# A change to a kernel

A Trainium2 kernel in Tile. Each change is traced through the code before it is run; then its result is given, and at the end why.

## The inputs

From the reference program:

~~~python
D_MODEL = 1024
BATCH = 1
SEQ = 128
DEPTH = 1
DEC_BATCH = 1
DEC_SEQ = 512
PAST_LEN = 128
GRID_W = 64
N_DIR = 2
D_LRU = 1024
LRU_HEADS = 16
LRU_BLOCK = D_LRU // LRU_HEADS
CONV_W = 4
LRU_C = 8.0
D_S5 = 512
S5_GROUP = 16
S5_GROUPS = D_S5 // S5_GROUP
S5_STATE = 64
D_FF = 2816
EPS = 1e-6
kernel_name = "hybrid_rglru_s5_diffusion_step"
~~~

The reference program's inputs, by name, type and shape:

~~~text
x_prompt: float32 [1, 128, 1024]
x_sample: float32 [1, 512, 1024]
c: float32 [1, 1024]
state_lru: float32 [1, 1, 2, 1024]
state_s5_re: float32 [1, 1, 2, 32, 64]
state_s5_im: float32 [1, 1, 2, 32, 64]
c_ctx: float32 [1024]
w_mod: float32 [1, 1024, 6144]
b_mod: float32 [1, 6144]
g_pre_mix: float32 [1, 1024]
g_post_mix: float32 [1, 1024]
g_pre_ffn: float32 [1, 1024]
g_post_ffn: float32 [1, 1024]
w_in: float32 [1, 1024, 2560]
conv_w: float32 [1, 4, 1024]
conv_b: float32 [1, 1024]
lru_w_r: float32 [1, 2, 16, 64, 64]
lru_b_r: float32 [1, 2, 1024]
lru_w_i: float32 [1, 2, 16, 64, 64]
lru_b_i: float32 [1, 2, 1024]
lru_lambda: float32 [1, 2, 1024]
s5_a_re: float32 [1, 2, 32, 64]
s5_a_im: float32 [1, 2, 32, 64]
s5_log_dt: float32 [1, 2, 32]
s5_b_re: float32 [1, 2, 32, 64, 16]
s5_b_im: float32 [1, 2, 32, 64, 16]
s5_c_re: float32 [1, 2, 32, 16, 64]
s5_c_im: float32 [1, 2, 32, 16, 64]
s5_d: float32 [1, 512]
s5_w_glu: float32 [1, 512, 512]
s5_b_glu: float32 [1, 512]
w_proj_lru: float32 [1, 1024, 1024]
w_proj_s5: float32 [1, 512, 1024]
w_gate: float32 [1, 1024, 2048]
b_gate: float32 [1, 2048]
w_out: float32 [1, 1024, 1024]
w_ff_in: float32 [1, 1024, 5632]
w_ff_out: float32 [1, 2816, 1024]
~~~

## The kernel

This version passes the check below. Parts that the changes do not touch are left out, as marked.

~~~python
import math
from collections import deque
from contextlib import ExitStack
import concourse.bass as bass
import concourse.tile as tile
from concourse import mybir
from concourse.masks import make_identity
from concourse._compat import with_exitstack
F32 = mybir.dt.float32
F32R = mybir.dt.float32r
AF = mybir.ActivationFunctionType
ALU = mybir.AluOpType
# ... lines 13 to 16 left out
NP = 128
NS = 512
T = NP + NS
HT = T // 2
TW = 648
TS = T + 2
# ... lines 23 to 33 left out
def hybrid_step_kernel(ctx: ExitStack, tc: tile.TileContext, A, y_prompt, y_sample, o_lru, o_re, o_im):
    nc = tc.nc
    PE, ACT, DVE, POOL, SP = nc.tensor, nc.scalar, nc.vector, nc.gpsimd, nc.sync
    ctx.enter_context(tc.manual_schedule())
    cp = ctx.enter_context(tc.tile_pool(name="const", bufs=1, side="left"))
    wp = ctx.enter_context(tc.tile_pool(name="weights", bufs=3, side="left"))
    hp = ctx.enter_context(tc.tile_pool(name="hn", bufs=2, side="left"))
    tp = ctx.enter_context(tc.tile_pool(name="tok", bufs=20, side="left"))
    psm = tc.tile_pool(name="ps", bufs=4, space=PSUM)
    ps = psm.__enter__()
    dp = ctx.enter_context(tc.tile_pool(name="dram", bufs=1, space=DRAM))
    def tt(out, a, b, op, eng=None):
        (eng or DVE).tensor_tensor(out=out, in0=a, in1=b, op=op)
    def act(out, in_, func, **kw):
        ACT.activation(out=out, in_=in_, func=func, **kw)
# ... lines 49 to 51 left out
        return ps.tile([128, 1024], F32, tag="q", name=name)
    def ttile(name, shape=(128, TW), dt=F32, pool=None):
        return (pool or tp).tile(list(shape), dt, tag="t", name=name)
# ... lines 55 to 75 left out
    POOL.memset(halfpi, math.pi / 2)
# ... lines 77 to 81 left out
    def keep_busy(n, src=None):
        q = psq("busy")
        src = ident if src is None else src
# ... lines 85 to 88 left out
    def unit(src, shape, split=True):
        units.append({"src": src, "shape": list(shape), "split": split})
        return len(units) - 1
    def fetch_to(n):
        while state["fetched"] < min(n, state["cap"]):
            u = units[state["fetched"]]
            pool, tag, bufs = u.get("rawpool", (wp, "raw", 4))
            u["raw"] = pool.tile(u["shape"], F32, tag=tag, bufs=bufs, name="raw")
            SP.dma_start(out=u["raw"], in_=u["src"])
            state["fetched"] += 1
    def split_next(eng=None, lo_eng=None, late=None):
        while state["split"] < len(units):
            i = state["split"]
            u = units[i]
            state["split"] += 1
            if not u["split"]:
                continue
            fetch_to(i + 1)
            pool, bufs = u.get("pool", (wp, 3))
            u["hi"] = pool.tile(u["shape"], F32R, tag="wh", bufs=bufs, name="wh")
            u["lo"] = pool.tile(u["shape"], F32R, tag="wl", bufs=bufs, name="wl")
            if eng is None:
                act(u["hi"], u["raw"], AF.Copy)
            else:
                eng.tensor_copy(out=u["hi"], in_=u["raw"])
            if late is None:
                tt(u["lo"], u["raw"], u["hi"], ALU.subtract, lo_eng)
            else:
                late.append(lambda: tt(u["lo"], u["raw"], u["hi"], ALU.subtract))
            fetch_to(i + 5)
            return True
        return False
    def use(i, ahead=2, eng=None):
        while True:
            done = [j for j in range(state["split"], len(units)) if units[j]["split"]]
            nxt = done[0] if done else len(units)
            n_ahead = sum(units[j]["split"] for j in range(i + 1, nxt))
            if nxt > i and (n_ahead >= ahead or not done):
                break
            split_next(eng)
        return units[i]["hi"], units[i]["lo"]
    def split_act(hi, lo, src, hi_eng="act", lo_eng=None):
        if hi_eng == "act":
            act(hi, src, AF.Copy)
        else:
            hi_eng.tensor_copy(out=hi, in_=src)
        tt(lo, src, hi, ALU.subtract, lo_eng)
    def mtile(q, w, x, ks, first=True, last=True, halves=(0, 1), ht=HT):
        n = len(ks)
        for a, k in enumerate(ks):
            wh, wl = w[a]
            xh, xl = x[k]
            for b, (ww, xx) in enumerate(((wh, xh), (wh, xl), (wl, xh))):
                for h in halves:
                    e = xx.shape[-1] if h else ht
                    mm(q[:, 512 - ht + h * ht:512 - ht + e], ww, xx[:, h * ht:e],
                       first and a == 0 and b == 0, last and a == n - 1 and b == 2)
    def wblocks(i, n=KD, c0=0, ahead=2, eng=None):
        hi, lo = use(i, ahead, eng)
        return [(hi[:, k, c0:c0 + 128], lo[:, k, c0:c0 + 128]) for k in range(n)]
    def colmajor(w, c0, n=128):
        return w[:, c0:c0 + n].rearrange("(k p) c -> p k c", p=128)
    w_in, w_gate, w_mod = A["w_in"][0], A["w_gate"][0], A["w_mod"][0]
    w_plru, w_ps5, w_out = A["w_proj_lru"][0], A["w_proj_s5"][0], A["w_out"][0]
    w_ffi, w_ffo, w_glu = A["w_ff_in"][0], A["w_ff_out"][0], A["s5_w_glu"][0]
    U_XS = [unit(colmajor(w_in, 2048 + m * 128), (128, KD, 128)) for m in range(4)]
    U_G, U_MOD = [], {1: [], 2: []}
    def mod_units(g, k):
        for a in range(2):
            c0 = g * 2048 + a * 1024
            U_MOD[g].append(unit(w_mod[k * 128:(k + 1) * 128, c0:c0 + 1024], (128, 1024), split=False))
    GO = [m for m in range(16) if m != 7] + [7]
    for m in range(15):
        U_G.append(unit(colmajor(w_gate, GO[m] * 128), (128, KD, 128)))
        if 6 <= m < 14:
            mod_units(1, m - 6)
    U_XA, U_GA = [], []
    U_GLU = None
    for c in range(0, 8, 2):
        for j in range(2):
            U_XA.append(unit(colmajor(w_in, (c + j) * 128), (128, KD, 128)))
        for j in range(2):
            U_GA.append(unit(colmajor(w_in, 1024 + (c + j) * 128), (128, KD, 128)))
            if c + j == 1:
# ... lines 173 to 186 stand in the diff
            U_PL[part, m] = unit(colmajor(w_plru, m * 128), (128, KD, 128))
        elif part == "a":
            U_PL[part, m] = unit(w_plru[0:KP * 128, m * 128:(m + 1) * 128].rearrange("(k p) c -> p k c", p=128),
                                 (128, KP, 128))
        else:
            U_PL[part, m] = unit(w_plru[KP * 128:, 0:NP1 * 128].rearrange("(k p) c -> p k c", p=128),
                                 (128, KD - KP, NP1 * 128))
    U_FI = []
    for m in range(KFF):
        U_FI.append([unit(colmajor(w_ffi, c), (128, KD, 128), split=m < 3) for c in (m * 128, DFF + m * 128)])
    U_FO = [[unit(w_ffo[b * 256:(b + 1) * 256, h * 512:(h + 1) * 512].rearrange("(k p) c -> p k c", p=128),
                  (128, 2, 512)) for b in range(KFF // 2)] for h in range(2)]
    s5p = tc.tile_pool(name="s5", bufs=1, side="right")
    s5 = s5p.__enter__()
    stp = tc.tile_pool(name="start", bufs=1, side="right")
    st = stp.__enter__()
    crow = ttile("crow")[0:16, 0:128]
    SP.dma_start(out=crow[0:8], in_=A["c_ctx"].rearrange("(k p) -> k p", p=128))
    SP.dma_start(out=crow[8:16], in_=A["c"][0].rearrange("(k p) -> k p", p=128))
    lr = st.tile([64, N5], F32, name="lr")
    li = st.tile([64, N5], F32, name="li")
    ldt = st.tile([64, 1], F32, name="ldt")
    ACT.dma_start(out=ldt, in_=A["s5_log_dt"][0].rearrange("d (g o) -> (d g) o", o=1))
    ACT.dma_start(out=lr, in_=A["s5_a_re"][0].rearrange("d g p -> (d g) p"))
    ACT.dma_start(out=li, in_=A["s5_a_im"][0].rearrange("d g p -> (d g) p"))
    def htile(name, dt, n):
        return hp.tile([128, KD * TS], dt, tag="H", name=name)[:, 0:n]
    xall = htile("xall", F32, 5 * D).rearrange("p (i c) -> p i c", i=5)
    ball = htile("ball", F32, 5 * D)
    br = ball[0:64, 0:3072].rearrange("p (a b) -> p a b", a=3)
    for i in range(5):
        SP.dma_start(out=xall[:, i], in_=A["x_prompt"][0] if i == 0 else A["x_sample"][0, (i - 1) * 128:i * 128, :])
    def b_load():
        for i, nm in enumerate(("s5_b_re", "s5_b_im", "s5_b_re")):
            ACT.dma_start(out=br[:, i, :], in_=A[nm][0].rearrange("d g p h -> (d g) (p h)"))
    rows = ttile("rows")
    vrow, h0row, srow, brow = rows[:, 0:128], rows[0:64, 128:256], rows[0:16, 256:384], rows[0:56, 384:512]
    POOL.dma_start(out=brow[0:48], in_=A["b_mod"][0].rearrange("(k p) -> k p", p=128))
    POOL.dma_start(out=brow[48:56], in_=A["g_pre_mix"][0].rearrange("(k p) -> k p", p=128))
    VOFF = {}
    off = 0
    DVE.memset(vrow, 0.0)
    for name, n in (("g_pre_ffn", 8), ("conv_w", 32), ("conv_b", 8), ("s5_d", 4),
                    ("s5_b_glu", 4), ("b_gate", 16), ("lru_b_r", 16), ("lru_b_i", 16), ("lru_lambda", 16)):
        src = A[name][0]
        if len(src.shape) == 2:
            src = src.rearrange("a (k p) -> (a k) p", p=128)
        else:
            src = src.rearrange("(k p) -> k p", p=128)
        POOL.dma_start(out=vrow[off:off + n], in_=src)
        VOFF[name] = off
        off += n
    POOL.dma_start(out=srow, in_=A["state_lru"][0, 0].rearrange("d (k p) -> (d k) p", p=128))
    POOL.dma_start(out=h0row[0:32], in_=A["state_s5_re"][0, 0].rearrange("d (g a) p -> (d g) (a p)", a=2))
    POOL.dma_start(out=h0row[32:64], in_=A["state_s5_im"][0, 0].rearrange("d (g a) p -> (d g) (a p)", a=2))
    wm, wmg = {}, []
    def wm_load(a, k, tag):
        if tag == "gp1":
            if not wmg:
                wmg.append(s5.tile([128, 4, 1024], F32, tag="gp1", name="wmg"))
            t = wmg[0][:, k % 4]
        else:
            t = wp.tile([128, 1024], F32, tag=tag, bufs=4 if tag == "raw" else 3, name="wm")
        SP.dma_start(out=t, in_=w_mod[k * 128:(k + 1) * 128, a * 1024:(a + 1) * 1024])
        wm[a, k] = t
    for k, tag in enumerate(("raw", "raw", "wh", "wl", "wh", "wl", "wh", "wl")):
        wm_load(1, k, tag)
    fetch_to(2)
    cst = cp.tile([128, KD, 32], F32, name="cst")
    DVE.memset(cst, 0.0)
    ct_ = ttile("ctanh")[0:16, 0:128]
    act(ct_, crow, AF.Tanh, scale=0.5)
    DVE.scalar_tensor_tensor(out=ct_, in0=ct_, scalar=1.0, in1=crow, op0=ALU.add, op1=ALU.mult)
    q = psq("q_c")
    transpose(q[:, 0:16], ct_)
    DVE.tensor_scalar(out=cst[:, :, 0:2], in0=q[:, 0:16].rearrange("p (s k) -> p k s", s=2), scalar1=0.5,
                      scalar2=None, op0=ALU.mult)
    dt = st.tile([64, 1], F32, name="dt")
    act(dt, ldt, AF.Exp)
    rr = st.tile([64, 12, N5], F32, name="rr")
# ... lines 267 to 275 left out
    def b_layout(i):
# ... lines 277 to 280 left out
        late_b.append(lambda d: act(B2[i][d], qv[:, d], AF.Copy) if i else DVE.tensor_copy(out=B2[i][d], in_=qv[:, d]))
# ... lines 282 to 351 left out
    POOL.memset(BB[:, 64], 0.0)
# ... lines 353 to 355 left out
        Gt.append(s5.tile([128, 2, 16, 8, H5], F32, tag=f"gp{d}", name=f"Gt{d}"))
# ... lines 357 to 396 left out
        bg.append((1.2, lambda d=d: bn_make(d)))
        bg.append((2.1, lambda d=d: cmul(d, gslot(d, 0), bn[d], FST[:, 0, 64:96], FX)))
# ... lines 399 to 422 left out
    def mod0_done(a, q, fill=None):
        row = ttile("mrow")[:, 0:256]
        act(row, q[:, 0:256], AF.Copy)
# ... lines 426 to 436 left out
    def mod_step(g, k, w):
        if k == 0:
            mq[g] = psq("q_m")
        for j in range(4):
            mm(mq[g][32 * j:32 * j + 32, 0:512], cst[:, k, :],
               w[j // 2][:, (j % 2) * 512:(j % 2) * 512 + 512], k == 0, k == KD - 1)
# ... lines 443 to 453 left out
    def mod_row(g):
        row = ttile("mrow")[:, 0:512]
        act(row, mq[g][:, 0:512], AF.Copy)
        return row
    def mod_done(g, pre=None, row=None):
        row = mod_row(g) if row is None else row
# ... lines 460 to 472 left out
    def mod_raw(g, k):
        fetch_to(U_MOD[g][2 * k + 1] + 1)
        return [units[U_MOD[g][2 * k + a]]["raw"] for a in range(2)]
    def vec_columns():
# ... lines 477 to 481 left out
        act(V, q[:, 0:128], AF.Copy)
        act(h0, q[:, 128:144], AF.Copy)
        act(bmt, q[:, 144:200], AF.Copy)
        act(s0, q[:, 512:576].rearrange("p (a b) -> p a b", a=2), AF.Copy)
# ... lines 486 to 494 left out
    for k in range(KD + 1):
        if k < KD:
# ... lines 497 to 500 left out
            if k in (4, 6):
                DVE.tensor_copy(out=t[:, 0:T], in_=q[:, 0:T])
            else:
                act(t[:, 0:T], q[:, 0:T], AF.Copy)
# ... lines 505 to 514 left out
    split_next(late=late)
# ... lines 516 to 535 left out
    def hn_make(k):
        t = xnT[k]
        seg = ((0, NP), (NP, T))
        for s, (a, b) in enumerate(seg):
            act(hnh[:, k, a:b], t[:, a:b], AF.Copy, scale=sc[:, 0, k, s:s + 1])
# ... lines 541 to 546 left out
    split_next()
# ... lines 548 to 581 left out
    def c_tables():
        for i, dst in enumerate((P0, Q0)):
            q = psq("q_cc")
            for o in range(8):
                transpose(q[:, o * 128:(o + 1) * 128], cr[:, o, i:i + 2, :])
            dv = dst.rearrange("p g h -> p (g h)")
            if i == 0:
                act(dv[0:64], q[0:64], AF.Copy)
                act(dv[64:128], q[64:128], AF.Copy, scale=-1.0)
            else:
                act(dv, q, AF.Copy)
    Ud = dp.tile([G5, H5, 8, NCH], F32, name="Ud")
    U = [ttile(f"U{i}") for i in range(4)]
    def Ug(g):
        return U[g // 8][:, (g % 8) * NCH:(g % 8 + 1) * NCH]
    def shift(q, bias=None, eng=None):
        b = cp.tile([128, 2], F32, tag="shift", bufs=2, name="shift")
        if eng is DVE:
            DVE.tensor_copy(out=b, in_=q[:, 832:834])
        elif bias is None:
            act(b, q[:, 832:834], AF.Copy)
        else:
            act(b, q[:, 832:834], AF.Identity, bias=bias)
        return b
    def seg_act(out, q, func, b):
        for s, (lo_, hi_) in enumerate(((0, NP), (NP, T))):
            act(out[:, lo_:hi_], q[:, 192 + lo_:192 + hi_], func, bias=b[:, s:s + 1])
    def xs_out(m, q):
        xu = ttile("xu")
        v = xu.rearrange("p (j c) -> p j c", c=NCH)
        DVE.memset(v[:, :, 16:17], 0.0)
        b = shift(q)
        act(v[:, :, 0:16], q[:, 192:320].rearrange("p (c j) -> p j c", j=8), AF.Identity, bias=b[:, 0:1])
        DVE.tensor_scalar(out=v[:, :, 17:81], in0=q[:, 320:832].rearrange("p (j c) -> p j c", j=8),
                          scalar1=b[:, 1:2], scalar2=None, op0=ALU.add)
        SP.dma_start(out=Ud[8 * m:8 * m + 8].rearrange("g h j c -> (g h) (j c)"), in_=xu)
    def u_load(m):
        for j in range(8):
            SP.dma_start(out=U[m][16 * j:16 * j + 16].rearrange("h (g c) -> h g c", c=NCH),
                         in_=Ud[8 * m:8 * m + 8, :, j, :].rearrange("g h c -> h g c"))
    xq = [psq(f"q_xs{m}") for m in range(2)]
    qm = psq("q_m")
    for k in range(KD):
        for m in range(2):
            w = [(units[U_XS[m]]["hi"][:, k], units[U_XS[m]]["lo"][:, k])]
            mtile(xq[m], w, hn, [k], first=k == 0, last=k == KD - 1, halves=(0,))
        mod0_step(0, k, qm)
        if k == 3:
            w2 = wblocks(U_XS[2], ahead=0)
            bg_run(5.4)
    mod0_done(0, qm)
    for i, nm in enumerate(("s5_c_re", "s5_c_im", "s5_c_re")):
        SP.dma_start(out=cr[:, :, i, :], in_=A[nm][0].rearrange("d (o g) h p -> (g h) (d o) p", g=8))
    shv = mod0[:, 0]
    DVE.tensor_copy(out=hnh[:, :, T:TS], in_=shv)
    tt(hnl[:, :, T:TS], shv, hnh[:, :, T:TS], ALU.subtract)
    xq.append(psq("q_xs2"))
    mtile(xq[2], w2, hn, range(KD), halves=(0,))
    softplus_exp()
    bg_run(4)
    for m in range(2):
        mtile(xq[m], wblocks(U_XS[m], ahead=0), hn, range(KD), halves=(1,))
        if m == 0:
            split_next()
        bg_run(2.4 + 1.0 * m)
        if m:
            u_load(m - 1)
        xs_out(m, xq[m])
    mtile(xq[2], w2, hn, range(KD), halves=(1,))
    w = wblocks(U_XS[3])
    bg_run(2.4)
    u_load(1)
    xs_out(2, xq[2])
    q = psq("q_xs")
    mtile(q, w, hn, range(KD))
    bg_run(6.6)
    u_load(2)
    xs_out(3, q)
    c_tables()
    stp.__exit__(None, None, None)
    fp = tc.tile_pool(name="scan", bufs=1, side="right")
# ... lines 663 to 671 stand in the diff
            ACT.dma_start(out=gd[GO[m]], in_=g[:, 0:T])
        return g[:, 0:T]
    def state_stage(d):
        bmt = {}
        def prep(p):
            q = psq("q_bt")
            for e in range(2):
                for ri in range(2):
                    transpose(q[:, (e * 2 + ri) * 128:(e * 2 + ri + 1) * 128],
                              Gt[d][:, ri, 2 * p + e].rearrange("p j h -> p (j h)"))
            b = ttile("bmt")
            act(b[:, 0:512], q[:, 0:512], AF.Copy)
            bmt[p] = b
        prep(0)
        yield
        prep(1)
        for lo_, n in ((0, 6), (6, 6), (12, 4)):
            q = psq("q_s")
            for gp in range(lo_, lo_ + n):
                p, e = divmod(gp, 2)
                for ri in range(2):
                    for a in range(2):
                        o = (e * 2 + ri) * 128 + a * 64
                        c = ri * 512 + (gp - lo_) * NCH
                        mm(q[64 * a:64 * a + 64, c:c + NCH], bmt[p][:, o:o + 64], Ug(2 * gp + a), True, True)
                if e and p < 6:
                    prep(p + 2)
            bg_run(2.6 if n == 6 else 1.6)
            src = q.rearrange("p (r c) -> p r c", r=2)[:, :, 0:n * NCH].rearrange("p r (g c) -> p r g c", c=NCH)
            dst = F[:, :, 16 * d + lo_:16 * d + lo_ + n]
            if d == 0:
                DVE.tensor_copy(out=dst[:, 0, :, 1:82], in_=src[:, 0])
                act(dst[:, 1, :, 1:82], src[:, 1], AF.Copy)
            else:
                for r in range(2):
                    for a, b, o in ((0, 16, 1), (17, 81, 18)):
                        dv, sv = dst[:, r, :, o:o + b - a], src[:, r, :, a:b][:, :, ::-1]
                        if r == 0:
                            DVE.tensor_copy(out=dv, in_=sv)
                        else:
                            act(dv, sv, AF.Copy)
        yield
    def scan_setup():
        DVE.memset(F[:, :, :, 0:1], 0.0)
        DVE.tensor_copy(out=F[:, :, :, 17], in_=s0)
    t1 = fpool.tile([128, 2, 32, 2], F32, name="sc1")
    t2 = fpool.tile([128, 2, 32, 2], F32, name="sc2")
    def scan_step(c):
        if c < 16:
            Hc, Hn = F[:, :, :, c::17][:, :, :, 0:2], F[:, :, :, c + 1::17][:, :, :, 0:2]
            n = 2
        else:
            Hc, Hn = F[:, :, :, 17 + c:18 + c], F[:, :, :, 18 + c:19 + c]
            n = 1
        if n == 1:
            t = t1.rearrange("p a g c -> p (a g c)").rearrange("p (a b g) -> p a b g", a=2, b=2)
            h, o = Hc[:, :, :, 0], Hn[:, :, :, 0]
            tt(t, h.unsqueeze(1).to_broadcast([128, 2, 2, 32]), MX, ALU.mult)
            tt(o, o, t[:, :, 0], ALU.add)
            tt(o, o, t[:, :, 1], ALU.add)
            return
        a, b = t1[:, :, :, 0:n], t2[:, :, :, 0:n]
        re = PR[:, 8, 64:96].unsqueeze(1).unsqueeze(3).to_broadcast([128, 2, 32, n])
        im = AX[:, 1].unsqueeze(3).to_broadcast([128, 2, 32, n])
        tt(a, Hc, re, ALU.mult)
        tt(b, Hc[:, ::-1], im, ALU.mult)
        tt(Hn, Hn, a, ALU.add)
        tt(Hn, Hn, b, ALU.add)
    def p_step(d, k, ab):
        a, b = [t[:, 0:512].rearrange("p (g h) -> p g h", h=H5) for t in ab]
        s = slice(32 * d, 32 * d + 32)
        tt(a, P0[:, s], PR[:, k, s].unsqueeze(2).to_broadcast([128, 32, H5]), ALU.mult)
        tt(b, Q0[:, s], PI[:, k, s].unsqueeze(2).to_broadcast([128, 32, H5]), ALU.mult)
        tt(Pt[d][:, :, k - 1 if d else 8 - k, :], a, b, ALU.subtract)
    Kd = dp.tile([G5, 32, 15 * H5], F32, name="Kd")
    dmask = s5.tile([128, 8, H5], F32, name="dmask")
    dcol = s5.tile([128, 8], F32, name="dcol")
    def k_setup():
        POOL.memset(dcol, 0.0)
        for j in range(4):
            POOL.dma_start(out=dcol[32 * j:32 * j + 16],
                           in_=A["s5_d"][0].rearrange("(q j h o) -> j h q o", q=8, j=4, o=1)[j])
        for j in range(4):
            tt(dmask[32 * j:32 * j + 32],
               ident[32 * j:32 * j + 32, 32 * j:32 * j + 16].unsqueeze(1).to_broadcast([32, 8, H5]),
               dcol[32 * j:32 * j + 32].unsqueeze(2).to_broadcast([32, 8, H5]), ALU.mult, POOL)
    def k_stage(qi):
# ... lines 759 to 770 left out
        act(kt, q[:, 0:240], AF.Copy)
# ... lines 772 to 783 left out
        Pt.append(s5.tile([128, 32, 8, H5], F32, tag=f"gp{d}", name=f"Pt{d}"))
# ... lines 785 to 787 left out
    gate_job(0)
# ... lines 789 to 792 left out
    next(sg0)
    bg_run(1.0)
    next(sg0)
    p_start(0)
    for k in range(1, 9):
        bg.append((2.1, lambda k=k: p_step(0, k, pab)))
    for d in range(2):
        bg.append((2.1, lambda d=d: bb_make(d)))
    for m in range(1, 3):
        gate_job(m)
        bg_run(GB)
    bg_run(upto="G1")
    next(sg1)
    gate_job(3)
    bg_run(GB)
    next(sg1)
# ... lines 809 to 812 left out
        bg.append((2.1, lambda k=k: p_step(1, k, pab)))
# ... lines 814 to 816 left out
    for m in range(4, 14):
        gate_job(m)
# ... lines 819 to 821 left out
        if m < 12:
            mod_step(1, m - 4, mod_raw(1, m - 4))
# ... lines 824 to 833 left out
    def y_states(ct):
        Hst = []
        for d in range(2):
# ... lines 837 to 839 left out
            for ri in range(2):
                for a in range(2):
                    for (o, n, p0) in (((0, 81, 0),) if d == 0 else ((0, 16, 0), (17, 64, 17))):
# ... lines 843 to 846 left out
                        if (ri + a) % 2:
                            act(dv, sv, AF.Copy)
                        else:
                            DVE.tensor_copy(out=dv, in_=sv)
            if d:
                POOL.memset(hv[:, :, :, 16:17], 0.0)
            Hst.append(h)
        return Hst
    def y_mm(ct, tks, Hst):
        ysb = [ttile(f"ysb{a}") for a in range(2)]
        for half in range(2):
# ... lines 858 to 867 left out
            for a in range(2):
                src = q[0:NCH, 0:512].rearrange("p (g j h) -> p j g h", g=4, j=8)[:, ::-1][:, 4 * a:4 * a + 4]
                dst = ysb[a][0:NCH, 0:512].rearrange("p (j g h) -> p j g h", j=4, g=8)[:, :, 4 * half:4 * half + 4]
                if a:
                    act(dst, src, AF.Copy)
# ... lines 873 to 875 left out
    def y_out(ct, ysb):
# ... lines 877 to 883 left out
        act(v[:, NP:T].rearrange("p (a j c) -> p a j c", a=2, j=4), qv[:, :, :, 17:81], AF.Gelu_apprx_tanh)
# ... lines 885 to 901 left out
    def lru_x(c, q):
        x = ttile("xap", pool=lps[-1])
        POOL.memset(x[:, 0:2], 0.0)
        POOL.memset(x[:, 130:133], 0.0)
        POOL.memset(x[:, 645:648], 0.0)
# ... lines 907 to 918 left out
    def lru_ul(c):
# ... lines 920 to 922 left out
        act(uh, u, AF.Copy)
        tt(ul, u, uh, ALU.subtract)
        fr[c] += (uh, ul)
    def lru_w(c):
        wh = ttile("lwh", dt=F32R, pool=lp)[:, 0:512].rearrange("p (a c) -> p a c", a=4)
        wl = ttile("lwl", dt=F32R, pool=lp)[:, 0:512].rearrange("p (a c) -> p a c", a=4)
        act(wh, lw[c % 2], AF.Copy)
# ... lines 930 to 937 left out
    def lru_gelu(c, q):
        g = ttile("gel")[:, 0:T]
        seg_act(g, q, AF.Gelu_apprx_tanh, shift(q))
        gel[c] = g
    def lru_raw(c, q):
        g = ttile("gel")[:, 0:T]
# ... lines 944 to 947 left out
        u, uh, ul, wh, wl = fr[c]
# ... lines 949 to 960 left out
    def lru_iu(c):
        u = fr.pop(c)[0]
        for d in range(2):
            tt(bk[c][d, 1], bk[c][d, 1], u, ALU.mult)
    def lru_decay(cs, between=None, then=None):
        ta = {}
        for c in cs:
            for d in range(2):
                ta[c, d] = ttile("ta", pool=lp)[:, 0:644]
                act(ta[c, d], bk[c][d, 0], AF.Tanh, scale=sp[:, 0, d * 8 + c:d * 8 + c + 1])
        if between:
            between()
        for c in cs:
            for d in range(2):
                act(bk[c][d, 0], bk[c][d, 0], AF.Exp, scale=sp[:, 1, d * 8 + c:d * 8 + c + 1])
        if then:
            then()
        for c in cs:
            for d in range(2):
                t = ta[c, d]
                act(t, t, AF.Sqrt)
        return ta
    def lru_drive(ta, cs):
        for c in cs:
            for d in range(2):
                t = ta[c, d]
                DVE.scalar_tensor_tensor(out=t, in0=bk[c][d, 0], scalar=1.0, in1=t, op0=ALU.add, op1=ALU.mult)
                tt(bk[c][d, 1], bk[c][d, 1], t, ALU.mult)
    def lru_scan(c):
        r = bk.pop(c)
# ... lines 991 to 1000 left out
        hf, hb = h[0][:, 0:T], h[1][:, 0:T]
        tt(hf, hf, hb, ALU.add)
        bk[c] = hf
    def lru_mul(c):
        tt(bk[c], bk[c], gel.pop(c), ALU.mult)
    def lru_split(c):
        hf = bk.pop(c)
        yh = ttile(f"yah{c}", dt=F32R, pool=lp)[:, 0:T]
        yl = ttile(f"yal{c}", dt=F32R, pool=lp)[:, 0:T]
        act(yh, hf, AF.Copy)
        tt(yl, hf, yh, ALU.subtract)
        ya.append((yh, yl))
        dump(f"ya{c}", hf)
# ... lines 1014 to 1016 left out
    gate_job(14)
# ... lines 1018 to 1028 left out
            hst = y_states(ct + 1)
        xq = lru_xa(ct) if ct < 2 else lru_ga(ct - 2)
        y_out(ct, ysb)
        if ct < 2:
            xs0.append(lru_x(ct, xq))
        else:
            lru_gelu(ct - 2, xq)
    fp.__exit__(None, None, None)
    s5p.__exit__(None, None, None)
    lpool = tc.tile_pool(name="lru", bufs=27, side="right")
    lp = lpool.__enter__()
    lps.append(lp)
    for i in range(2):
        lw.append(lp.tile([128, 4, 128], F32, tag=f"lw{i}", bufs=1, name=f"lw{i}"))
        DVE.memset(lw[i], 0.0)
        lw_fetch(i)
    for ct in range(4):
        v = vs[ct]
        vh = ttile(f"vsh{ct}", dt=F32R, pool=lp)[:, 0:T]
        vl = ttile(f"vsl{ct}", dt=F32R, pool=lp)[:, 0:T]
        DVE.tensor_copy(out=vh, in_=v[:, 0:T])
        tt(vl, v[:, 0:T], vh, ALU.subtract)
        vsh.append((vh, vl))
    yf, ys = [], []
    def glu_job(m):
        q = psq("q_glu")
        mtile(q, wblocks(U_GLU[m // 2], 4, (m % 2) * 128), vsh, range(4))
        g = ttile("sg")[:, 0:T]
        act(g, q[:, 192:832], AF.Sigmoid, bias=vec("s5_b_glu", m))
        tt(g, g, vs[m][:, 0:T], ALU.mult)
        yf.append(g)
        dump(f"ys{m}", g)
    for m in range(4):
        glu_job(m)
        if m % 2:
            lru_conv(m // 2, xs0[m // 2])
            lru_ul(m // 2)
    softplus()
    for c in range(2):
        lru_w(c)
    for c in range(2, 8, 2):
        q = lru_xa(c)
        if c > 2:
            lru_scan(c - 4)
        xs = [lru_x(c, q)]
        q = lru_xa(c + 1)
        if c > 2:
            lru_scan(c - 3)
            lru_mul(c - 4)
            lru_mul(c - 3)
        lru_conv(c, xs[0])
        xs.append(lru_x(c + 1, q))
        lru_gates(c - 2)
        lru_gates(c - 1)
        lru_conv(c + 1, xs[1])
        gq = [lru_ga(c)]
        def front():
            lru_iu(c - 2)
            lru_iu(c - 1)
            for j in range(2):
                lru_ul(c + j)
            for j in range(2):
                lru_w(c + j)
            gq.append(lru_ga(c + 1, ahead=1))
        def s5_split():
            for m, g in enumerate(yf):
                yh = ttile(f"ysh{m}", dt=F32R)[:, 0:T]
                yl = ttile(f"ysl{m}", dt=F32R)[:, 0:T]
                act(yh, g, AF.Copy)
                tt(yl, g, yh, ALU.subtract)
                ys.append((yh, yl))
            split_next()
        if c < 6:
            ta = lru_decay((c - 2, c - 1), front, split_next)
        else:
            ta = lru_decay((c - 2, c - 1), None, lambda: [front(), s5_split()])
        lru_drive(ta, (c - 2, c - 1))
        if c > 2:
            lru_split(c - 4)
            lru_split(c - 3)
# ... lines 1109 to 1116 stand in the diff
    mp = []
# ... lines 1118 to 1126 stand in the diff
        w = [(hi[:, k - k0, c0:c0 + 128], lo[:, k - k0, c0:c0 + 128]) for k in ks]
        mtile(q, w, ya, ks, first, last)
    pl1 = []
    def pl_first(m):
        q = psq("q_pl")
        pl_mm(q, "a", m, range(KP))
# ... lines 1133 to 1175 stand in the diff
    mt = {}
    def mix_add(m):
        tt(mp[m], pt[m], mp[m], ALU.add, POOL)
        dump(f"m{m}", mp[m])
    def mix_split(m):
        if m == 7:
            mix_add(m)
        mh = ttile(f"mh{m}", dt=F32R)[:, 0:T]
        ml = ttile(f"ml{m}", dt=F32R)[:, 0:T]
        act(mh, mp[m], AF.Copy)
        tt(ml, mp[m], mh, ALU.subtract)
        mt[m] = (mh, ml)
# ... lines 1188 to 1196 stand in the diff
                for i in range(NP1):
                    q = psq("q_pl")
                    pl_mm(q, "b", i, range(KP, KD))
                    tt(plp[:, i], q[:, 192:832], plp[:, i], ALU.add)
# ... lines 1201 to 1206 stand in the diff
                pt[m] = gts[:, m] if m < 7 else ttile("t7")[:, 0:T]
# ... lines 1208 to 1214 stand in the diff
            transpose(q[0:16, 0:128], nl.rearrange("p d k -> p (d k)"))
            nlo = ttile("nlo", pool=lp)
            DVE.tensor_copy(out=nlo[0:16, 0:128], in_=q[0:16, 0:128])
# ... lines 1218 to 1224 stand in the diff
    wo = wop.__enter__()
    for k in range(3, 8):
        units[U_WO[k]]["pool"] = (wo, 5)
    for k in range(6, 8):
        units[U_WO[k]]["rawpool"] = (wo, "x1", 2)
    G1 = [wo.tile([128, D], F32, tag=f"G1{s}", bufs=1, name=f"G1{s}") for s in range(2)]
    x1d = dp.tile([5, 128, D], F32, name="x1d")
    hn2h = htile("hn2h", F32R, KD * T).rearrange("p (k t) -> p k t", k=KD)
    hn2l = htile("hn2l", F32R, KD * T).rearrange("p (k t) -> p k t", k=KD)
    st2 = cp.tile([128, 5, 4], F32, name="st2")
    xr = {}
    def x_load(i):
        t = wo.tile([128, D], F32, tag="xr", bufs=2, name="xr")
        src = A["x_prompt"][0] if i == 0 else A["x_sample"][0, (i - 1) * 128:i * 128, :]
        SP.dma_start(out=t, in_=src)
        xr[i] = t
    def rstd(o, eng_sum):
        DVE.tensor_scalar(out=o, in0=eng_sum, scalar1=1.0 / D, scalar2=EPS, op0=ALU.mult, op1=ALU.add)
        DVE.reciprocal(out=o, in_=o)
        act(o, o, AF.Sqrt)
    xn2 = {}
    def wo_mm(i, mid):
        q = psq("q_wo")
        tok = slice(128 * i, 128 * i + 128)
        for k in range(KD):
            if k in mid:
                mid[k]()
            if i == 0:
                use(U_WO[k], min(3, 7 - k))
            wh, wl = use(U_WO[k], 0)
            mh, ml = mt[k]
            for b, (xx, ww) in enumerate(((mh, wh), (ml, wh), (mh, wl))):
                for h in range(2):
                    mm(q[:, h * 512:(h + 1) * 512], xx[:, tok], ww[:, h * 512:(h + 1) * 512],
                       k == 0 and b == 0, k == KD - 1 and b == 2)
        return q
    def wo_evac(i, q):
        s = min(i, 1)
        x1 = wo.tile([128, D], F32, tag="x1", bufs=2, name="x1")
        act(x1, q, AF.Square, accum_out=st2[:, i, 0:1])
        rstd(st2[:, i, 1:2], st2[:, i, 0:1])
        DVE.scalar_tensor_tensor(out=x1, in0=q, scalar=st2[:, i, 1:2], in1=G1[s], op0=ALU.mult, op1=ALU.mult)
        tt(x1, x1, xr.pop(i), ALU.add)
        SP.dma_start(out=x1d[i], in_=x1)
        dump(f"x1_{i}", x1)
        w = wo.tile([128, D], F32, tag="xw", bufs=2, name="xw")
        act(w, x1, AF.Square, accum_out=st2[:, i, 2:3])
        rstd(st2[:, i, 3:4], st2[:, i, 2:3])
        DVE.tensor_scalar(out=w, in0=x1, scalar1=st2[:, i, 3:4], scalar2=None, op0=ALU.mult)
        xn2[i] = w
    def hn2_tile(i):
        s = min(i, 1)
        tok = slice(128 * i, 128 * i + 128)
        w = xn2.pop(i)
        q = psq("q_x2")
        for k in range(KD):
            transpose(q[:, k * 128:(k + 1) * 128], w[:, k * 128:(k + 1) * 128])
        w3 = w.rearrange("p (k t) -> p k t", k=KD)
        for k in range(KD):
            DVE.tensor_scalar(out=w3[:, k], in0=q[:, k * 128:(k + 1) * 128], scalar1=sc[:, 1, k, s:s + 1],
                              scalar2=sh[:, 1, k, s:s + 1], op0=ALU.mult, op1=ALU.add)
        for a in range(2):
            ks = slice(4 * a, 4 * a + 4)
            act(hn2h[:, ks, tok], w3[:, ks], AF.Copy)
            tt(hn2l[:, ks, tok], w3[:, ks], hn2h[:, ks, tok], ALU.subtract)
    for i in range(5):
        mid = {7: lambda: hn2_tile(i - 1)} if i else {3: lambda: mix_split(7)}
        if i == 4:
            mid[3] = lambda: [split_next(lo_eng=(DVE, POOL, POOL)[j]) for j in range(3)]
        q = wo_mm(i, mid)
        if i == 4:
            f = [ttile(f"f{k}") for k in range(KD)]
            for k in range(KD):
                tt(f[k][:, 0:512], hn2h[:, k, 0:512], hn2l[:, k, 0:512], ALU.add, POOL)
        if i == 0:
            for s in range(2):
                SP.dma_start(out=G1[s], in_=gsc[0, s:s + 1, :].to_broadcast([128, D]))
            x_load(0)
            x_load(1)
        elif i < 4:
# ... lines 1305 to 1323 left out
    def ff_act(m):
        s = ttile("sl")[:, 0:T]
        a, b = [ffq.pop(j)[:, 128:768] if j < 3 else ffq.pop(j)[:, 192:832] for j in (2 * m, 2 * m + 1)]
# ... lines 1327 to 1339 left out
    lo_t, hi_t = slice(0, HT), slice(HT, T)
# ... lines 1341 to 1345 left out
    def sums(m):
# ... lines 1347 to 1349 left out
        tt(s12[:, 0], rb[:, 0:KH], rb[:, KH:KD], ALU.add, POOL)
        tt(s12[:, 1], s12[:, 0], ra[:, 0:KH], ALU.subtract, POOL)
        tt(s34[:, 0], ra[:, 0:KH], rb[:, 0:KH], ALU.subtract, POOL)
        tt(s34[:, 1], ra[:, KH:KD], s12[:, 1], ALU.subtract, POOL)
        return ra, s12, s34, rb[:, KH:KD]
    def wsplit(src, small=False):
# ... lines 1356 to 1358 left out
        act(hi, src, AF.Copy)
# ... lines 1360 to 1365 left out
    for k in range(KD):
        tt(f[k][:, 512:T], hn2h[:, k, 512:T], hn2l[:, k, 512:T], ALU.add)
    tk = [[ttile("tk")[:, 0:T].rearrange("p (j t) -> p j t", j=2) for j in range(2)] for k in range(KH)]
    for k in range(KH):
# ... lines 1370 to 1373 left out
        tt(b[:, 0], q[:, hi_t], p[:, hi_t], ALU.subtract, POOL)
    for k in range(KH):
        tt(tk[k][1][:, 1], f[k + KH][:, lo_t], tk[k][0][:, 1], ALU.subtract, POOL)
    ff_mm(0, (1,))
    split_next()
    for k in range(KH):
        act(Th[:, 0:2, k], tk[k][0], AF.Copy)
# ... lines 1381 to 1383 left out
    split_next()
    ff_mm(2, (1,))
    def t3_split():
        for k in range(KH):
            act(Th[:, 2, k], tk[k][1][:, 0], AF.Copy)
            tt(Tl[:, 2, k], tk[k][1][:, 0], Th[:, 2, k], ALU.subtract)
    def t4_split():
        for k in range(KH):
            act(hn2h[:, k, hi_t], tk[k][1][:, 1], AF.Copy)
            tt(hn2l[:, k, hi_t], tk[k][1][:, 1], hn2h[:, k, hi_t], ALU.subtract)
    ff_mm(3)
    split_next()
# ... lines 1396 to 1413 left out
    def act_split(m, pool):
        s = acts[m]
        hi, lo = [ttile(f"a{n}{m}", (128, TW if pool is tp else T), F32R, pool)[:, 0:T] for n in "hl"]
        act(hi, s, AF.Copy)
        tt(lo, s, hi, ALU.subtract)
        acts[m] = (hi, lo)
    for m in range(3, KFF):
# ... lines 1421 to 1423 left out
        s = (ttile(f"act{m}") if m < NTP else ttile(f"act{m}", (128, T), pool=fpool))[:, 0:T]
        prod(X, x1[0], B11)
        act(m1, X[:, 0:HT], AF.Copy)
# ... lines 1427 to 1431 left out
        act(m5, Y[:, 0:HT], AF.Copy)
        prod(X, x2[1], T2, False)
        act(u2, X[:, 0:HT], AF.Copy)
# ... lines 1435 to 1438 left out
        else:
            split_next()
        prod(X, x3[0], T3, False)
        act(u3, X[:, 0:HT], AF.Copy)
        if more:
            y2 = wsplit(sm[1])
        else:
            split_next()
        prod(Y, x3[1], B22, False)
        tt(s[:, hi_t], Y[:, 0:HT], u2, ALU.add)
        tt(u3, u3, m5, ALU.add, POOL)
# ... lines 1450 to 1452 left out
        else:
            split_next()
# ... lines 1455 to 1473 left out
        wh, wl = w
# ... lines 1475 to 1515 left out
    for i in (0, 4, 2, 1, 3):
# ... lines 1517 to 1533 left out
        else:
            DVE.scalar_tensor_tensor(out=o0, in0=f0[i], scalar=r, in1=o0, op0=ALU.mult, op1=ALU.add)
            tt(o1, t, o1, ALU.add, POOL)
# ... lines 1537 to 1561 left out
~~~

## The check

Each version is built for the chip and then run in the instruction-level simulator with its race detector on. The run must end, and the outputs must be finite and agree with the reference within bounds. A version can fail by a data race, a semaphore race, a deadlock, NaN or inf, wrong values, a read of memory that it has not written, or a refusal by the build. The simulator fills memory that was never written with NaN and refuses most reads of bytes that still belong to an earlier tile. Tile gives a tile its slot at its first write; tiles of one tag take their slots in the order in which the code first writes them, while other ready work may be reordered; a deadlock over slots is found when the kernel is built.

## Change 1, to the kernel above

~~~diff
--- before.py
+++ after.py
@@ -173,14 +173,17 @@
                 U_GLU = [unit(w_glu[:, m * 256:m * 256 + 256].rearrange("(k p) c -> p k c", p=128), (128, 4, 256))
                          for m in range(2)]
     U_G.append(unit(colmajor(w_gate, GO[15] * 128), (128, KD, 128)))
-    U_PS = [unit(w_ps5[:, m * 256:m * 256 + 256].rearrange("(k p) c -> p k c", p=128), (128, 4, 256))
-            for m in range(4)]
+    U_PS = []
+    for m in range(4):
+        if m == 3:
+            mod_units(2, 0)
+        U_PS.append(unit(w_ps5[:, m * 256:m * 256 + 256].rearrange("(k p) c -> p k c", p=128), (128, 4, 256)))
     NP1, KP = 3, 6
     U_PL, U_WO = {}, []
     items = [("a", m) for m in range(NP1)] + [("f", NP1), ("b", 0)] + [("f", m) for m in range(NP1 + 1, 8)]
     for j, (part, m) in enumerate(items + [("o", k) for k in range(8)]):
-        if 2 <= j < 10:
-            mod_units(2, j - 2)
+        if j in (1, 2, 3, 4, 6, 7, 8):
+            mod_units(2, len(U_MOD[2]) // 2)
         if part == "o":
             U_WO.append(unit(w_out[m * 128:(m + 1) * 128, :], (128, 1024)))
         elif part == "f":
@@ -663,9 +666,12 @@
     fpool = fp.__enter__()
     F = fpool.tile([128, 2, 32, 82], F32, name="F")
     gd = dp.tile([16, 128, T], F32, name="gd")
-    def gate_job(m, pool=None):
+    def gate_mm(m):
         q = psq("q_g")
         mtile(q, wblocks(U_G[m]), hn, range(KD))
+        return q
+    def gate_job(m, pool=None, q=None):
+        q = gate_mm(m) if q is None else q
         g = ttile("gate", pool=pool)
         seg_act(g, q, AF.Sigmoid, shift(q, vec("b_gate", GO[m])))
         if pool is None:
@@ -1109,8 +1115,8 @@
         for j in range(2):
             (lru_gelu if c < 6 else lru_raw)(c + j, gq[j])
         warm(AF.Sigmoid)
+    gq15 = gate_mm(15)
     gate_t = {}
-    gate_job(15)
     def gate_load(m):
         gate_t[m] = ttile("gld")[:, 0:T]
         POOL.dma_start(out=gate_t[m], in_=gd[m])
@@ -1118,9 +1124,13 @@
     def ps5(m):
         q = psq("q_p5")
         mtile(q, wblocks(U_PS[m // 2], 4, (m % 2) * 128, ahead=0), ys, range(4))
-        t = gate_t.pop(8 + m)
-        tt(t, q[:, 192:832], t, ALU.mult)
-        mp.append(t)
+        mp.append(ttile("mp")[:, 0:T])
+        act(mp[m], q[:, 192:832], AF.Copy)
+        tt(mp[m], mp[m], plp[:, NP1 + m] if m < 8 - NP1 else gate_t.pop(8 + m), ALU.mult, POOL)
+    steps = iter(range(8))
+    def step():
+        k = next(steps)
+        mod_step(2, k, mod_raw(2, k))
     def pl_mm(q, part, m, ks, first=True, last=True):
         hi, lo = use(U_PL[part, 0 if part == "b" else m], 0)
         c0, k0 = (m * 128, KP) if part == "b" else (0, 0)
@@ -1133,43 +1143,50 @@
         act(plp[:, m], q[:, 192:832], AF.Copy)
     split_next()
     lru_gates(6)
+    gate_job(15, q=gq15)
     lru_gates(7)
-    for m in range(8, 14):
-        gate_load(m)
     lru_scan(4)
     lru_scan(5)
     lru_mul(4)
     lru_mul(5)
     plp = htile("plp", F32, KD * T).rearrange("p (m t) -> p m t", m=8)
     gts = htile("gts", F32, KD * T).rearrange("p (m t) -> p m t", m=8)
+    for m in range(8 - NP1):
+        POOL.dma_start(out=plp[:, NP1 + m], in_=gd[8 + m])
+    gate_load(13)
+    gate_load(14)
     for m in range(8):
-        POOL.dma_start(out=gts[:, m], in_=gd[m])
+        ACT.dma_start(out=gts[:, m], in_=gd[m])
     split_next()
-    ps5(0)
     lru_iu(6)
     lru_iu(7)
-    gate_load(14)
-    gate_load(15)
-    ps5(1)
-    ta = lru_decay((6, 7), None, lambda: [lru_split(4), lru_split(5)])
+    def front():
+        ps5(0)
+        ps5(1)
+        split_next()
+        lru_split(4)
+        lru_split(5)
+    ta = lru_decay((6, 7), None, front)
+    step()
     ps5(2)
+    ps5(3)
     split_next()
-    ps5(3)
     lru_drive(ta, (6, 7))
     for c in (6, 7):
         act(gel[c], gel[c], AF.Gelu_apprx_tanh)
     ps5(4)
+    step()
+    ps5(5)
     split_next()
-    ps5(5)
+    gate_load(15)
     lru_scan(6)
+    ps5(6)
+    ps5(7)
     split_next()
-    ps5(6)
     lru_scan(7)
-    ps5(7)
     lru_mul(6)
     lru_mul(7)
-    split_next()
-    mod_step(2, 0, mod_raw(2, 0))
+    step()
     pl_first(0)
     lru_split(6)
     lru_split(7)
@@ -1188,9 +1205,9 @@
     pt = {}
     for j, (part, m) in enumerate(items):
         if j:
+            if part in "af" and j < 7:
+                step()
             split_next()
-            if j < 8:
-                mod_step(2, j, mod_raw(2, j))
             if part == "a":
                 pl_first(m)
             elif part == "b":
@@ -1201,6 +1218,7 @@
                     tt(plp[:, i], plp[:, i], gts[:, i], ALU.mult)
                     pt[i] = plp[:, i]
                     mix_add(i)
+                mix_split(NP1)
             else:
                 q = psq("q_pl")
                 pl_mm(q, "f", m, range(KD))
@@ -1208,7 +1226,7 @@
                 tt(pt[m], q[:, 192:832], gts[:, m], ALU.mult)
                 if m < 7:
                     mix_add(m)
-                for i in {NP1 + 1: (NP1,), NP1 + 2: (0, 1), NP1 + 3: (2, 4), NP1 + 4: (5,)}.get(m, ()):
+                for i in {NP1 + 1: (0, 1), NP1 + 2: (2, 4), NP1 + 3: (5,), NP1 + 4: (6,)}.get(m, ()):
                     mix_split(i)
         if j == 2:
             q = psq("q_nl")
@@ -1218,7 +1236,6 @@
             SP.dma_start(out=o_lru[0, 0].rearrange("d (k p) -> (d k) p", p=128), in_=nlo[0:16, 0:128])
         if j == 3:
             pre2 = mod_pre(2)
-    mix_split(6)
     fetch_to(state["split"] + 4)
     lpool.__exit__(None, None, None)
     wop = tc.tile_pool(name="wo", bufs=5, side="right")
~~~

### Trace

1. Hunks in order.
- Unit list: `U_PS` is built in a loop, with `mod_units(2, 0)` before `U_PS[3]`. The other seven pairs go before items j = 1, 2, 3, 4, 6, 7, 8. Tags raw (4), wh/wl (3).
- `gate_job` is split into `gate_mm` plus an optional `q`. PSUM tag q, 4 slots of two banks.
- `gate_mm(15)` is issued early, its evacuation later.
- `ps5` now allocates an `mp` tile (tp, 20 slots), copies on ACT, and multiplies on POOL by `plp[:, NP1 + m]` or a `gate_t` tile. `step()` is new.
- Middle hunk: `gate_job(15, q=gq15)` after `lru_gates(6)`; gates 8..12 go into `plp`; gts loads move to ACT; `front()` runs inside `lru_decay`; steps and splits are reordered.
- Items loop: step condition, `mix_split(NP1)` at part b, new split table, trailing `mix_split(6)` removed.

2. Are all eight mod units built, with the right rows? `len(U_MOD[2]) // 2` is 1 after the first pair, then 2..7. Seven values of j give k = 1..7. All eight exist.

3. Is `step()` called exactly eight times? Three calls come before the loop (k = 0, 1, 2). Items are j0 a0, j1 a1, j2 a2, j3 f3, j4 b, j5 f4, j6 f5, j7 f6, j8 f7. The test `part in "af" and j < 7` holds for j = 1, 2, 3, 5, 6, giving k = 3..7. So `k == 0` and `k == KD - 1` each occur once. `mod_pre(2)` at j == 3 ran with steps pending before as well (then k = 4..7, now 6 and 7); its body is left out.

4. Gate data. `GO[15]` is 7, so `gate_job(15)` writes `gd[7]`, emitted before the gts loads. `gd[8..12]` go to `plp[:, 3..7]`, and `ps5(m)` for m < 5 reads `plp[:, 3 + m]`, which is gate 8+m. `ps5(5..7)` pop 13, 14, 15; `gate_load(15)` stands before `ps5(7)`. `pl_first` and part b write only `plp[:, 0..2]`. No column overlaps, and every name is bound before its first call.

5. Tag H has two slots. `plp` and `gts` replace the hn pair, whose last printed PE reader is `gate_mm(15)`, emitted before both loads. For these slots the POOL and ACT queues wait for earlier PE work. `gd` is a pool tile, so Tile orders the load of `gd[7]` after its store.

6. Operands. `act(mp[m], q[:, 192:832], AF.Copy)` reads PSUM on ACT and writes fp32 SBUF. The POOL product has three SBUF operands; the Trainium skill's PSUM page forbids GpSimd only PSUM access, and none occurs here.

7. Raw ring. Numbering: PS0=0, PS1=1, PS2=2, M0=3,4, PS3=5, a0=6, M1=7,8, a1=9, M2=10,11, a2=12, M3=13,14, f3=15, M4=16,17, b0=18, f4=19, M5=20,21, f5=22, M6=23,24, f6=25, M7=26,27, f7=28, o0=29. Counted strictly, as if the slots were a ring, raw x needs x-4 consumed, and SP is in order. Does any split need a mod raw whose step PE reaches only after that split's own consumer?
- a0 (6) needs 2, done. a1 (9) needs 5, and SP passes 7, 8 after step 0, already emitted.
- a2 (12) needs 8: step 1, emitted before.
- f3 (15) needs 11: step 2, emitted after the split. ACT waits, but PE's step 2 needs only raws 10, 11, whose slots 6, 7 are free. It closes.
- b0 (18) needs 14: step 3, just before it. f4 (19) needs 15. Step 5 needs 20, 21, hence 16, 17: step 4.
- f6 (25) needs 21: step 5 at j3. f7 (28) needs 24: step 6 at j5. o1 and o2 need 26, 27: step 7 at j6.
The ring never closes on itself. `state["cap"]` is set in left-out lines.

8. wh/wl ring, three slots. `gate_mm(15)` leaves PS0 and PS1 split. PS2 takes G15's slot, with its matmuls already emitted. PS3 takes PS0's slot: ACT stops there until `ps5(1)` on PE, emitted later in `front`. Does PE need anything ACT issues after that stop? `ys`, PS0 and the evacuations of the gate quarters all precede it, so no. Next, a0 in `front` waits for `ps5(3)`: PE runs step 0, `ps5(2)`, `ps5(3)`. a1 waits for `ps5(5)`, a2 for `ps5(7)`, f3 for `pl_first(0)`, whose `ya` 0..5 exist because `front` runs `lru_split(4)` and `(5)`.

9. PSUM in those stops. At the a0 stop, `ps5(0)` and `ps5(1)` copies are ahead of the split, so live tiles are mq, `ps5(2)`, `ps5(3)`: three of four. The a1 stop has mq, `ps5(4)`, `ps5(5)`; the a2 stop mq, `ps5(6)`, `ps5(7)`. At j4, DVE waits in f6's low split for PE's three b tiles; with mq that is exactly four, and f3's product precedes the split on DVE. It fits. `gq15` stays live over `lru_gates(6)`, leaving three slots; that body is left out.

10. Token slots, 20. Entering the `ps5` run: ys 8, gel 6 and 7, gates 13 and 14 make 12. After `mp` 0..4 it is 17, with `mp` 5 18, then gate 13 is freed and gate 15 returns it to 18. `mp` 6 gives 19, gate 14 leaves, `mp` 7 gives 19. Even with two temporaries from `lru_scan(6)` (body partly left out), one of which outlives it, the peak is 20. In the items loop, apart from the tiles of `mod_pre(2)` (body left out), before `mix_split(6)` there are twelve split tiles, mp6, mp7 and t7, 15; two more make 17.

11. Split order. `mix_split(3)` at j4 follows `mix_add(3)` at j3. m=4 splits 0, 1 after part b; m=5 takes 2, 4; m=6 takes 5, whose addition has just been emitted (f5 was j6); m=7 takes 6. `mix_split(7)` stays in `wo_mm`. Each index is split once, and POOL's product in `ps5` precedes POOL's addition.

12. mq matmuls fall between complete `ps5` groups in other banks. By the Trainium skill's PSUM page, a first matmul clears only its own bank and quadrants, so no partial sum is lost.

13. Weighing: no fault was found on the printed lines. The riskiest new access is the early hold of mq while ACT stops at a0; `ps5(0)` and `ps5(1)` standing before `split_next()` in `front` close it. Residual risk lies in the hidden bodies of `lru_gates`, `lru_scan` and `mod_pre`, and would show as a deadlock. The forecast is a pass.

Verdict before the run: it passes the check (chance of passing: 83 in 100).

### Result

The version passed the check. It also gave the right result on a Trainium2 chip.

## Why change 1 passed

A near version deadlocked:

~~~text
DeadlockException: Deadlock detected!
Tile q_p5_4964 (needed by I-4965, InstMatmult from kernel.py::50) is waiting for a slot of tag 'q' of pool 'ps' (bufs=4); all of that tag's slots are held by q_m_4921, q_p5_4853, q_p5_4881, q_p5_4926.
Tile raw_4847 (needed by I-4848, InstDMACopy from kernel.py::97) is waiting for a slot of tag 'raw' (without tag= or offset=, a tile's tag is its name) of pool 'weights' (bufs=4); all of that tag's slots are held by raw_4698, raw_4700, raw_4702, raw_4825.
[cut]
~~~

From that version to this one:

~~~diff
--- before.py
+++ after.py
@@ -176,12 +176,12 @@
     U_PS = []
     for m in range(4):
+        if m == 3:
+            mod_units(2, 0)
         U_PS.append(unit(w_ps5[:, m * 256:m * 256 + 256].rearrange("(k p) c -> p k c", p=128), (128, 4, 256)))
-        if m % 2:
-            mod_units(2, m // 2)
     NP1, KP = 3, 6
     U_PL, U_WO = {}, []
     items = [("a", m) for m in range(NP1)] + [("f", NP1), ("b", 0)] + [("f", m) for m in range(NP1 + 1, 8)]
     for j, (part, m) in enumerate(items + [("o", k) for k in range(8)]):
-        if part in "af" and 1 <= j < 8:
+        if j in (1, 2, 3, 4, 6, 7, 8):
             mod_units(2, len(U_MOD[2]) // 2)
         if part == "o":
@@ -1162,7 +1162,7 @@
     lru_iu(7)
     def front():
-        split_next()
         ps5(0)
         ps5(1)
+        split_next()
         lru_split(4)
         lru_split(5)
@@ -1170,22 +1170,21 @@
     step()
     ps5(2)
+    ps5(3)
     split_next()
-    ps5(3)
     lru_drive(ta, (6, 7))
     for c in (6, 7):
         act(gel[c], gel[c], AF.Gelu_apprx_tanh)
     ps5(4)
-    split_next()
     step()
     ps5(5)
+    split_next()
     gate_load(15)
     lru_scan(6)
     ps5(6)
+    ps5(7)
     split_next()
-    ps5(7)
     lru_scan(7)
     lru_mul(6)
     lru_mul(7)
-    split_next()
     step()
     pl_first(0)
@@ -1207,7 +1206,7 @@
     for j, (part, m) in enumerate(items):
         if j:
-            split_next()
             if part in "af" and j < 7:
                 step()
+            split_next()
             if part == "a":
                 pl_first(m)
~~~

The tight place is ACT's stop at the first `split_next()` in `front`. By then PS1, PS2 and PS3 hold the three wh/wl slots, so splitting unit a0 needs PS1's slot, which frees only after `ps5(3)` on PE. `ps5` now evacuates through `act(mp[m], q[:, 192:832], AF.Copy)`, on that same ACT queue.

In this version `ps5(0)` and `ps5(1)` stand before `split_next()`, so both copies are issued ahead of the stop. PE then needs only the `mod_step` tile and the tiles of `ps5(2)` and `ps5(3)`: three of four q slots.

The near version put `split_next()` first. Its message lists `q_m_4921`, `q_p5_4853`, `q_p5_4881` and `q_p5_4926` as holders, with `q_p5_4964` waiting. The numbers give the creation order: `q_m` comes after two `q_p5` tiles and before the third, as step 0 comes after `ps5(0)` and `ps5(1)` in that code. The holders are therefore step 0, `ps5(0)`, `ps5(1)` and `ps5(2)`, with `ps5(3)` waiting. The cycle: `ps5(3)` needs a q slot, its release needs a copy behind the a0 split, and that split needs `ps5(3)`. The waiting `raw_4847` is likely a consequence: in the near version's unit order the oldest raws still held are a mod pair, which only a later `step()` on the stopped PE reads.

The rule comes from code and message: `bufs=4` for q, `bufs` 3 for wh/wl, and instructions of one queue in code order. Other moved splits and the unit order also differ, so this swap alone is not run.

The trace in hindsight. Steps 8 and 9 decided it: a0 waits for `ps5(3)`, and with both copies ahead of the split three of four q tiles are live; step 13 names the closing line, and the near version's message shows the same hold. The pass settles the open doubts over the left-out bodies of `lru_gates`, `lru_scan` and `mod_pre`, on which steps 3, 9 and 10 partly rested, and over the token peak of 20 in step 10, as far as the build finds slot cycles. The chip result is separate evidence that the values are right there.

To carry over. When PSUM evacuation moves onto the queue that also splits weights, check at each split that can stop the queue that the copies PE needs, to reach the matmuls freeing the weight slot, are issued earlier, counting every live PSUM tile against the pool's slots.
